# A change to a kernel

A Trainium2 kernel in Tile for eight cores. Each change is traced through the code before it is run; then its result is given, and at the end why.

## The inputs

From the reference program:

~~~python
D_MODEL = 1024
BATCH = 1
SEQ = 512
DEPTH = 1
CHUNK = 64
MEM_LEN = 256
NORM_EPS = 1e-6
GN_EPS = 1e-5
LRU_W = 512
LRU_BLOCKS = 8
LRU_BW = LRU_W // LRU_BLOCKS
CONV_W = 4
LRU_C = 8.0
CA_HEADS = 8
CA_HD = 64
CA_PREV = 8
CA_BAND = (CA_PREV + 1) * CHUNK
REL_CLIP = 128
RET_HEADS = 8
RET_HD = 64
RET_VD = 64
DIFF_HEADS = 4
DIFF_HD = 64
DIFF_VD = 2 * DIFF_HD
Q_BLOCK = 128
MX_HEADS = 4
MX_HD = 128
N_GROUPS = 4
EXP_PER_GROUP = 8
N_EXPERTS = N_GROUPS * EXP_PER_GROUP
TOP_K = 2
D_EXPERT = 512
MOE_BLOCK = 256
N_BRANCH = 4
BRANCH_W = 512
SPLIT_WIDTHS = (
    LRU_W, LRU_W,
    CA_HEADS * CA_HD, CA_HEADS * CA_HD, CA_HEADS * CA_HD,
    RET_HEADS * RET_HD, RET_HEADS * RET_HD, RET_HEADS * RET_VD, RET_HEADS * RET_VD,
    DIFF_HEADS * 2 * DIFF_HD, DIFF_HEADS * 2 * DIFF_HD, DIFF_HEADS * DIFF_VD,
    N_BRANCH * D_MODEL,
)
IN_COLS = sum(SPLIT_WIDTHS)
kernel_name = "hybrid_lru_chunkattn_retention_diffattn_hmoe"
~~~

The reference program's inputs, by name, type and shape, before any split over the cores:

~~~text
x: bfloat16 [1, 512, 1024]
mem: bfloat16 [1, 256, 1024]
norm_mix: bfloat16 [1, 1024]
w_in: bfloat16 [1, 1024, 10240]
conv_w: bfloat16 [1, 4, 512]
conv_b: bfloat16 [1, 512]
lru_wa: bfloat16 [1, 8, 64, 64]
lru_ba: bfloat16 [1, 512]
lru_wx: bfloat16 [1, 8, 64, 64]
lru_bx: bfloat16 [1, 512]
lru_lambda: bfloat16 [1, 512]
ca_rel_bias: bfloat16 [1, 8, 257]
diff_lambda: bfloat16 [1, 4, 64]
diff_subln: bfloat16 [1, 128]
w_branch: bfloat16 [1, 4, 512, 1024]
w_out: bfloat16 [1, 1024, 1024]
norm_mem: bfloat16 [1, 1024]
mem_norm: bfloat16 [1024]
w_mq: bfloat16 [1, 1024, 512]
w_mk: bfloat16 [1, 1024, 512]
w_mv: bfloat16 [1, 1024, 512]
w_mo: bfloat16 [1, 512, 1024]
norm_ffn: bfloat16 [1, 1024]
w_group: bfloat16 [1, 1024, 4]
b_group: bfloat16 [1, 4]
w_router: bfloat16 [1, 1024, 32]
b_router: bfloat16 [1, 32]
w1: bfloat16 [1, 32, 1024, 512]
w3: bfloat16 [1, 32, 1024, 512]
w2: bfloat16 [1, 32, 512, 1024]
final_norm: bfloat16 [1024]
~~~

## The kernel

This version passes the check below. Parts that the changes do not touch are left out, as marked.

~~~python
import numpy as np
import ml_dtypes
import concourse.bass as bass
from concourse import mybir
BF = mybir.dt.bfloat16
FH = mybir.dt.float16
F32 = mybir.dt.float32
U32 = mybir.dt.uint32
ALU = mybir.AluOpType
ACT = mybir.ActivationFunctionType
AX = mybir.AxisListType
ALLC = ("core_a", "core_b", "hbm")
GROUPS = [list(range(8))]
NEG = -1.0e30
CAP = 72
LOW = min(CAP, 64)
PAIR = 128
NXB = -(-(512 - LOW) // LOW)
def input_shard_spec():
    return {
        "conv_w": (None, None, ALLC),
        "conv_b": (None, ALLC),
# ... lines 23 to 56 left out
def kernel(tc, ins, outs):
    nc = tc.nc
    cb_d, dec_d, pc_d = _consts(nc)
    V, S, G, PE = nc.vector, nc.scalar, nc.gpsimd, nc.tensor
    mm = PE.matmul
    def stt(out, in0, scalar, in1, op0, op1, **kw):
        return V.scalar_tensor_tensor(out, in0, scalar, in1, op0, op1, **kw)
    with tc.sbuf_pool(name="base", bufs=1) as base, \
         tc.sbuf_pool(name="arena", bufs=1) as ar, \
         tc.psum_pool(name="ps", bufs=6) as pp:
        def ps(shape, dt=F32):
            return pp.tile(shape, dt, tag="ps", bufs=6, name="ps")
        def warm(n):
            pw = ps([128, 512])
            for _ in range(n):
                mm(pw[:], wz[:, 0:128], wz[:])
        def T(shape, dt, name):
            return base.tile(shape, dt, name=name)
        KB = 1024
        class Region:
            def __init__(self, start, size):
                self.start, self.end, self.cur = start, start + size, start
            def __call__(self, shape, dt, name, bufs=1, tag=None):
                n = int(np.prod(shape[1:])) * mybir.dt.size(dt)
                n = (n + 31) // 32 * 32
                o = self.cur
                self.cur += n * bufs
                assert self.cur <= self.end, (name, self.cur, self.end)
                return ar.tile(shape, dt, name=name, tag=tag or name, bufs=bufs, offset=o)
        RB = Region(0, 64 * KB)
# ... lines 87 to 92 left out
        ew = [None] * 4
        mo = None
        def load_expert(reg, e, a=None):
            a = a or reg([128, 8, 1024], BF, f"w13_{e}")
            c = reg([128, 4, 1024], BF, f"w2_{e}")
            nc.sync.dma_start(out=a[:, :, 0:512], in_=ins["w1"][0, e].rearrange("(k p) n -> p k n", p=128))
            nc.sync.dma_start(out=a[:, :, 512:1024], in_=ins["w3"][0, e].rearrange("(k p) n -> p k n", p=128))
            nc.sync.dma_start(out=c[:], in_=ins["w2"][0, e].rearrange("(k p) n -> p k n", p=128))
            ew[e] = (a, c)
        cb = T([128, 1152], BF, "cb")
        ident, jrev, abase = cb[:, 0:128], cb[:, 128:256], cb[:, 256:768]
# ... lines 104 to 118 left out
        id2 = T([128, 128], BF, "id2")
        wz = T([128, 512], FH, "wz")
        onesf = T([64, 128], F32, "onesf")
        junk = T([128, 2], F32, "junk")
        lg = T([128, 40], F32, "lg")
        thr = T([128, 16], F32, "thr")
        it32 = T([128, 96], F32, "it32")
        ith = T([128, 4, CAP], FH, "ith")
        sy = T([128, 8, 3, 64], FH, "sy")
        sg = T([128, 8, 4, 64], FH, "sg")
# ... lines 129 to 132 left out
        G_MEM, G_FFN, G_FIN = 0, 8, 16
        CB, CS = 64 * KB, 100 * KB
        if True:
            RX = Region(CB, 16 * KB)
            R1 = Region(CB + 16 * KB, CS - 16 * KB)
            RL = Region(CB, 16 * KB)
            Q = R1
            ET = mybir.EngineType
            mo = tc.manual_schedule(engines={ET.SP, ET.Activation, ET.DVE, ET.PE})
            mo.__enter__()
            ms = tc.manual_schedule(engines={ET.Pool})
            ms.__enter__()
            hi64 = slice(64, 128)
            xin = RX([128, 4, 1024], BF, "xin")
            for t in range(4):
# ... lines 148 to 154 left out
            nc.scalar.dma_start(out=pmix[:], in_=ins["norm_mix"][0].rearrange("(a b) -> a b", a=8))
            nc.scalar.dma_start(out=lamc[hi64], in_=ins["lru_lambda"][0].unsqueeze(1))
            for i, nm in enumerate(("conv_b", "lru_ba", "lru_bx")):
                nc.sync.dma_start(out=prow[29 + i:30 + i, 64:128], in_=ins[nm][:, :])
            nc.sync.dma_start(out=prow[25:29, 64:128], in_=ins["conv_w"][0])
            nc.sync.dma_start(out=cb[:, 128:1152], in_=cb_d[:, 128:1152])
            pid = nc.sync.partition_id()
            V.memset(wz[:], 0.0)
            V.memset(mh[:], -0.5)
            V.memset(onesf[:], 1.0)
            V.memset(junk[:], 1.0)
            for i in range(18):
                pw = ps([128, 512])
                mm(pw[:], wz[:, 0:128], wz[:])
            cq = Q([128, 512], FH, "cq")
            ck = Q([128, 512], FH, "ck")
# ... lines 171 to 188 left out
            G.dma_start(out=wlr[64:128, 1, 64:128], in_=ins["lru_wx"][0, 0])
            for i, nm in enumerate(("norm_mem", "norm_ffn")):
                G.dma_start(out=prow[8 * i:8 * i + 8, :], in_=ins[nm][0].rearrange("(a b) -> a b", a=8))
            G.dma_start(out=prow[16:24, :], in_=ins["final_norm"][:].rearrange("(a b) -> a b", a=8))
            G.dma_start(out=prow[24:25, :], in_=ins["diff_subln"][:, :])
            frd = nc.dram_tensor("frow_d", [640], BF)
            off = dict(ax=0, ag=512, bq=1024, bk=1536, bv=2048, cq=2560, ck=3072, cv=3584, cg=4096, dq=4608, dk=5120, dv=5632, g=6144)
            def wsl(start, n):
                return ins["w_in"][0, :, bass.ds(start, n)].rearrange("(k p) n -> p k n", p=128)
            brev = Q([128, 512], BF, "brev")
            w1t = Q([128, 8, 128], BF, "wi1")
# ... lines 200 to 204 left out
            def load2(wt, lo, hi):
                nc.sync.dma_start(out=wt[:, :, 0:64], in_=wsl(pid * 64 + off[lo], 64))
                nc.sync.dma_start(out=wt[:, :, 64:128], in_=wsl(pid * 64 + off[hi], 64))
            nc.sync.dma_start(out=pc[:], in_=pc_d[bass.ds(pid, 1)].rearrange("a p c -> (a p) c"))
            load2(w3t, "bq", "dq")
            load2(w4t, "bk", "dk")
# ... lines 211 to 216 left out
            def rstd_pow(out, ssum, n, eps):
                t = base.tile(list(ssum.shape), F32, tag="rsm", bufs=4, name="rsm")
                V.tensor_scalar(t[:], ssum, 1.0 / n, eps, ALU.mult, ALU.add)
                G.tensor_tensor(out, t[:], mh[0:ssum.shape[0], 0:ssum.shape[1]], ALU.pow)
# ... lines 221 to 223 left out
            for t in range(4):
                if t % 2 == 1:
                    S.activation(xn[:, t], xin[:, t], ACT.Square, accum_out=ssx[:, t:t + 1])
                else:
                    stt(xn[:, t], xin[:, t], 1.0, xin[:, t], ALU.mult, ALU.mult, accum_out=ssx[:, t:t + 1])
            V.tensor_copy(identh[:], ident)
            V.tensor_scalar(id2[:], ident, 2.0, None, ALU.mult)
            ptm = ps([128, 8], BF)
            PE.transpose(ptm[:], pmix[:], ident[0:8, 0:8])
            for h in range(2):
                rstd_pow(rx[:, 2 * h:2 * h + 2], ssx[:, 2 * h:2 * h + 2], 1024.0, 1e-6)
# ... lines 235 to 238 left out
            G.tensor_copy(frow[:, 0:384], rel[:, 256:257].to_broadcast([1, 384]))
            rev = bass.AP(tensor=rel[:].tensor, offset=rel[:, 256:257].offset, ap=[rel[:].ap[0], (-1, 257)])
            G.tensor_copy(frow[:, 383:640], rev)
            G.dma_start(out=frd[:].unsqueeze(0), in_=frow[:])
            mmem = Q([128, 8], BF, "mmem")
            G.dma_start(out=mmem[:], in_=ins["mem_norm"][:].rearrange("(p k) -> p k", k=8))
# ... lines 245 to 248 left out
            G.dma_start(out=wrt[:, :, 4:36], in_=ins["w_router"][0].rearrange("(k p) n -> p k n", p=128))
            nc.sync.dma_start(out=brev[:], in_=bass.AP(tensor=frd, offset=0, ap=[(1, 128), (1, 512)]))
            nc.sync.dma_start(out=wgt[:], in_=wsl(pid * 512 + off["g"], 512))
            dec = Q([128, 512], F32, "dec")
# ... lines 253 to 258 left out
            nc.sync.dma_start(out=wmv[:], in_=ins["w_mv"][0].rearrange("(p k) n -> p k n", k=8))
            nc.sync.dma_start(out=xmy[:], in_=ins["x"][0, bass.ds(pid * 64, 64), :])
            wb = ins["w_branch"][0]
            nc.sync.dma_start(out=wab[0:64], in_=wb[1].rearrange("(r p) n -> p r n", p=64))
# ... lines 263 to 270 left out
            for t in range(4):
                for k in range(8):
                    PE.transpose(pts[k // 2][:, k % 2, 128 * t:128 * t + 128], xn[:, t, 128 * k:128 * k + 128], identh[:])
            for k in range(8):
                if k in (2, 3, 6):
                    S.activation(hT[:, k], pts[k // 2][:, k % 2], ACT.Copy, scale=gmix[:, k:k + 1])
                else:
                    V.tensor_scalar(hT[:, k], pts[k // 2][:, k % 2], gmix[:, k:k + 1], None, ALU.mult)
            def proj(wt):
                p = ps([128, 512])
                for k in range(8):
                    mm(p[:], wt[:, k], hT[:, k], start=(k == 0), stop=(k == 7))
                return p
            islope = Q([128, 128], BF, "islope")
            dcw = Q([128, 4, 128], FH, "dcw")
            vv = Q([128, 4, 256], FH, "vv")
            def s8(ap):
                return ap.rearrange("p (s c) -> p s c", s=8)
            p = proj(w3t)
            S.mul(bq[0:64], p[0:64], 0.125)
            V.tensor_scalar(dq[hi64], p[hi64], 0.125, None, ALU.mult)
            V.tensor_scalar(islope[:], ident, pc[:, 0:1], None, ALU.mult)
            p = proj(w4t)
            S.copy(bdk[:], p[:])
            def params():
                pt = ps([128, 48], BF)
                PE.transpose(pt[:], prow[:], ident[0:48, 0:48])
                V.tensor_copy(prm[:], pt[:])
                V.tensor_scalar(lr[hi64, 6:8], prm[hi64, 30:32], 0.5, None, ALU.mult)
                for j in range(4):
                    V.tensor_scalar(dcw[:, j], ident, prm[:, 25 + j:26 + j], None, ALU.mult)
                V.tensor_scalar(sub8[:], prm[:, 24:25], 0.8, None, ALU.mult)
            nsp = lr[hi64, 5:6]
            sp_ = Q([128, 8], F32, "sp_")
            def lc(i):
                return sp_[hi64, i:i + 1]
            def f_sp0():
                stt(lc(0), lamc[hi64], -1.0, lamc[hi64], ALU.mult, ALU.min)
                S.activation(lc(1), lc(0), ACT.Exp)
                V.tensor_scalar(lr[hi64, 3:4], lamc[hi64], -1.0, 0.0, ALU.mult, ALU.max)
            def f_sp1():
                V.tensor_scalar(lc(2), lc(1), 2.0, None, ALU.add)
                V.reciprocal(lc(3), lc(2))
                stt(lc(4), lc(1), 2.0, lc(3), ALU.mult, ALU.mult)
                S.activation(lc(5), lc(4), ACT.Exp)
                V.tensor_scalar(lc(6), lc(1), 1.0, None, ALU.add)
            def f_sp2():
                V.tensor_tensor(lc(2), lc(6), lc(5), ALU.add)
                V.tensor_tensor(lc(0), lc(6), lc(5), ALU.subtract)
                V.reciprocal(lc(3), lc(2))
                V.tensor_tensor(lc(0), lc(0), lc(3), ALU.mult)
                stt(lc(4), lc(0), 2.0, lc(4), ALU.mult, ALU.add)
            def f_sp3():
                V.tensor_tensor(lr[hi64, 4:5], lc(4), lr[hi64, 3:4], ALU.add)
                V.tensor_scalar(nsp, lr[hi64, 4:5], -4.0, None, ALU.mult)
            def f_p1():
                p = proj(w1t)
                S.copy(xr[hi64, 3:515], p[hi64])
                V.tensor_copy(cq[0:64], p[0:64])
            cgt = Q([128, 4, 64], F32, "cgt")
            cgs = Q([128, 4, 64], F32, "cgs")
            def f_v(t):
                p = ps([128, 320])
                for k in range(8):
                    mm(p[:], hT[:, k, 128 * t:128 * t + 128], wvt[:, k], start=(k == 0), stop=(k == 7))
                if t % 2 == 0:
                    S.copy(vv[:, t], p[:, 0:256])
                else:
                    V.tensor_copy(vv[:, t], p[:, 0:256])
                S.activation(cgt[:, t], p[:, 256:320], ACT.Tanh, scale=0.5)
                stt(cgs[:, t], cgt[:, t], 1.0, p[:, 256:320], ALU.add, ALU.mult)
            def f_conv():
                p = ps([128, 512])
                for j in range(4):
                    mm(p[:], dcw[:, j], xr[:, j:j + 512], start=(j == 0), stop=(j == 3))
                S.activation(xc[hi64], p[hi64], ACT.Identity, bias=prm[hi64, 29:30])
# ... lines 347 to 351 left out
            def f_lru1():
                pr, pi = ps([128, 512]), ps([128, 512])
                mm(pr[:], wlr[:, 0], xc[:])
                mm(pi[:], wlr[:, 1], xc[:])
                S.activation(tr[hi64], pr[hi64], ACT.Tanh, bias=lr[hi64, 6:7], scale=0.5)
                S.activation(ti[hi64], pi[hi64], ACT.Tanh, bias=lr[hi64, 7:8], scale=0.5)
            def f_lru2():
                S.activation(av[hi64], tr[hi64], ACT.Exp, bias=nsp, scale=nsp)
                S.activation(tt_[hi64], tr[hi64], ACT.Tanh, bias=nsp, scale=nsp)
                S.activation(tr[hi64], av[hi64], ACT.Square)
                stt(cv[hi64], ti[hi64], 1.0, xc[hi64], ALU.add, ALU.mult)
            def f_lru3():
                stt(tt_[hi64], tr[hi64], 1.0, tt_[hi64], ALU.add, ALU.mult)
            def f_lru4():
                S.activation(tr[hi64], tt_[hi64], ACT.Sqrt, scale=-0.25)
            def f_lru5():
                V.tensor_tensor(cv2[hi64], cv[hi64], tr[hi64], ALU.mult)
            def f_lru6():
                V.tensor_tensor_scan(hs[hi64], av[hi64], cv2[hi64], 0.0, ALU.mult, ALU.add)
            def f_lru7():
                stt(sy[hi64, :, 0, :], s8(hs[hi64]), 0.5, s8(g1[hi64]), ALU.mult, ALU.mult)
            def f_p2():
                p = proj(w2t)
                V.tensor_copy(xg[hi64], p[hi64])
                S.mul(ck[0:64], p[0:64], 0.125)
                G.tensor_tensor(g1[hi64], xg[hi64], xg[hi64], ALU.mult)
                G.tensor_scalar(g2[hi64], g1[hi64], 0.044715, 1.0, ALU.mult, ALU.add)
                G.tensor_tensor(g1[hi64], g2[hi64], xg[hi64], ALU.mult)
            def f_gelu():
                S.activation(g2[hi64], g1[hi64], ACT.Tanh, scale=0.7978845608028654)
            def f_gelu2():
                stt(g1[hi64], g2[hi64], 1.0, xg[hi64], ALU.add, ALU.mult)
            def f_gate(j):
                p = ps([128, 512])
                for k in range(8):
                    mm(p[:], wgt[:, k, 128 * j:128 * j + 128], hT[:, k], start=(k == 0), stop=(k == 7))
                S.activation(sg[:, :, j, :], s8(p[:]), ACT.Tanh, scale=0.5)
# ... lines 389 to 394 left out
            def A1(n):
                w, i = tiles[n]
                nk = 128 * (i + 1)
                if i == 3:
                    pos[w] = pp.tile([128, 512], F32, tag="ac", bufs=2, name="ac")
                qt, bl, br = (bq, jrev, brev[:]) if w == 0 else (dq, islope[:], abase)
                sp = ps([128, 512])
                mm(sp[:, 0:nk], qt[:, 128 * i:128 * i + 128], bdk[:, 0:nk], start=True, stop=False)
                mm(sp[:, 0:nk], bl, br[:, 512 - nk:512], start=False, stop=True)
                V.tensor_reduce(sts[n][:, 0:1], sp[:, 0:nk], axis=AX.X, op=ALU.max, negate=True)
                S.activation(pes[n % 3][:, 0:nk], sp[:, 0:nk], ACT.Exp, bias=sts[n][:, 0:1], accum_out=sts[n][:, 1:2])
            def A2(n):
                nk = 128 * (tiles[n][1] + 1)
                V.reciprocal(sts[n][:, 2:3], sts[n][:, 1:2])
                V.tensor_scalar(pns[n % 3][:, 0:nk], pes[n % 3][:, 0:nk], sts[n][:, 2:3], None, ALU.mult)
            def B(n):
                w, i = tiles[n]
                nk = 128 * (i + 1)
                ptp = ps([128, 512], FH)
                for kb in range(i + 1):
                    PE.transpose(ptp[:, 128 * kb:128 * kb + 128], pns[n % 3][:, 128 * kb:128 * kb + 128], identh[:])
                if n in (0, 4, 5, 6):
                    S.copy(pTs[n % 3][:, 0:nk], ptp[:, 0:nk])
                else:
                    V.tensor_copy(pTs[n % 3][:, 0:nk], ptp[:, 0:nk])
            def C(n):
                w, i = tiles[n]
                for kb in range(i + 1):
                    lv = vv[:, kb, 0:128] if w == 0 else vv[:, kb, 128:256]
                    mm(pos[w][:, 128 * i:128 * i + 128], lv, pTs[n % 3][:, 128 * kb:128 * kb + 128], start=(kb == 0), stop=(kb == i))
                if i == 0:
                    if w == 0:
                        S.copy(sy[0:64, :, 0, :], s8(pos[w][0:64]))
                    else:
                        S.copy(sy[:, :, 2, :], s8(pos[w][:]))
            sd = Q([128, 4, 512], FH, "sd")
            dtab = dec
            on0 = Q([128, 4, 64], F32, "on0")
            on = Q([128, 4, 2, 64], FH, "on")
            def f_ret1(kb):
                nq = 512 - 128 * kb
                sp = ps([128, 512])
                mm(sp[:, 0:nq], ck[:, 128 * kb:128 * kb + 128], cq[:, 128 * kb:512])
                V.tensor_tensor(sd[:, kb, 0:nq], sp[:, 0:nq], dtab[:, 0:nq], ALU.mult)
            def f_ret2():
# ... lines 440 to 452 left out
                G.tensor_tensor(rc[:], rct[:], mh[:, 0:4], ALU.pow)
                return po, ba, rc
            def f_ret2b(po, ba, rc):
                nmr = Q([128, 4], F32, "nmr")
                stt(nmr[:], ba[:, :, 0], -1.0, rc[:], ALU.mult, ALU.mult)
                for i in range(4):
                    S.activation(on0[:, i], po[:, i], ACT.Identity, bias=nmr[:, i:i + 1], scale=rc[:, i:i + 1])
            def f_ret2c():
                for d in range(2):
                    stt(on[:, :, d], on0[:], 0.5, cgs[:], ALU.mult, ALU.mult)
            def f_ret3():
                ptp = ps([128, 512], FH)
                for i in range(4):
                    PE.transpose(ptp[:, 128 * i:128 * i + 128], on[:, i].rearrange("p a b -> p (a b)"), identh[:])
                V.tensor_copy(sy[:, :, 1, :], s8(ptp[:]))
            msm = Q([128, 2], F32, "msm")
# ... lines 469 to 471 left out
            def f_mem1():
                S.activation(mT[:].rearrange("p a b -> p (a b)"), memt[:], ACT.Square, accum_out=msm[:, 0:1])
                rstd_pow(msm[:, 1:2], msm[:, 0:1], 1024.0, 1e-6)
                V.tensor_copy(mmf[:], mmem[:])
            def f_mem2a():
                V.tensor_scalar(memn, memt[:], msm[:, 1:2], None, ALU.mult)
            def f_mem2b():
                for kh in range(2):
                    pt = ps([128, 4, 128], FH)
                    for k4 in range(4):
                        PE.transpose(pt[:, k4], memn.rearrange("p (c k) -> p k c", k=8)[:, 4 * kh + k4], identh[:])
                    V.tensor_tensor(mT[:, 4 * kh:4 * kh + 4], pt[:], mmf[:, 4 * kh:4 * kh + 4].unsqueeze(2).to_broadcast([128, 4, 128]), ALU.mult)
            def f_mem3():
                pk = ps([128, 2, 128])
                for k in range(8):
                    mm(pk[:, 0], wmk[:, k], mT[:, k], start=(k == 0), stop=(k == 7))
                for k in range(8):
                    mm(pk[:, 1], mT[:, k], wmv[:, k], start=(k == 0), stop=(k == 7))
                S.copy(skv[:].rearrange("p (a b) -> p a b", a=2), pk[:])
            def f_x():
                pt = ps([128, 8, 64], BF)
                for k in range(8):
                    PE.transpose(pt[:, k], xmy[:, 128 * k:128 * k + 128], ident[0:64, 0:64])
                S.copy(xT[:], pt[:])
            dl = Q([128, 8], F32, "dl")
            dlt = Q([128, 64], F32, "dlt")
            def f_dlam1():
                for i in range(2):
                    stt(dlt[:], dlam[:, 2 * i], 1.0, dlam[:, 2 * i + 1], ALU.mult, ALU.mult, accum_out=dl[:, i:i + 1])
                S.activation(dl[:, 2:4], dl[:, 0:2], ACT.Exp)
            def f_dlam2():
                V.tensor_sub(dl[:, 4:5], dl[:, 3:4], dl[:, 2:3])
                V.tensor_scalar(nlam[:], dl[:, 4:5], 0.2, None, ALU.subtract)
# ... lines 505 to 526 left out
        with tc.collective(replica_groups=GROUPS, shared_outs=[ry[:], rg[:], rkv[:]], sems=3) as cc:
            s1, s2, s3 = cc.sems
            cc.remote_dma_broadcast_einops(ry[:], sy[:], remote_sem=s3, rearrange="R p S j c -> S p R j c")
            f_gate(3)
            S.copy(wmo[0:1, 0, 0:1], ident[0:1, 0:1])
            V.memset(lg[:], NEG)
            G.iota(thr[:], pattern=[[LOW, 16]], base=0, channel_multiplier=0, allow_small_or_imprecise_dtypes=True)
            G.iota(it32[:], pattern=[[1, 96]], base=0, channel_multiplier=0, allow_small_or_imprecise_dtypes=True)
            for e in range(4):
                V.tensor_scalar(ith[:, e], it32[:, 0:CAP], -1.0 if e % 2 else 1.0, float(CAP) if e % 2 else 1.0, ALU.mult, ALU.add)
            wmqh = wmq[:].bitcast(FH)
            for k in range(8):
# ... lines 539 to 544 left out
            RE = Region(CB, 16 * KB)
            E2 = Region(CB + 40 * KB, 24 * KB)
            R2 = Region(CB + 64 * KB, 27 * KB)
            Q = RE
            load_expert(Region(CB + 16 * KB, 24 * KB), 1)
            E3 = Region(0, 24 * KB)
            def fl(t):
                return t[:].rearrange("p a b -> p (a b)")
            def gk(b):
                return rg[:, 2 * b:2 * b + 2].rearrange("p r j c -> p (r j c)")
            ryv = ry[:].rearrange("p (h m) j c -> p h m j c", m=2)
            od = Q([128, 4, 64], F32, "od")
# ... lines 557 to 564 left out
            def ab(d):
                ds_ = slice(128 * d, 128 * d + 128)
                for r in range(8):
                    mm(pb[:, d], wab[0:64, r, ds_], ry[0:64, r, 0, :], start=(r == 0), stop=(r == 7))
                    mm(pa[:, d], wab[hi64, r, ds_], ry[hi64, r, 0, :], start=(r == 0), stop=(r == 7))
# ... lines 570 to 580 left out
            rd = Q([64, 4, 64], F32, "rd")
            V.tensor_tensor(rd[:], ident[0:64, 0:64].unsqueeze(1).to_broadcast([64, 4, 64]), sv[:].unsqueeze(2).to_broadcast([64, 4, 64]), ALU.mult)
        if True:
            prd = ps([128, 256])
# ... lines 585 to 592 left out
            po = [pp.tile([128, 4, 64], F32, tag="ac", bufs=2, name="ac") for _ in range(2)]
# ... lines 594 to 604 left out
            Q = R2
# ... lines 606 to 608 left out
            for d in range(8):
                pz = po[d // 4][:, d % 4]
                mm(pz, id2[:], xT[:, d], start=True, stop=False)
                for k in range(8):
                    mm(pz, wout[:, k, 128 * d:128 * d + 128], mg[:, k], start=False, stop=(k == 7))
            S.mul(x1h[:, 0:4], po[0][:], 0.5)
            V.tensor_scalar(x1h[:, 4:8], po[1][:], 0.5, None, ALU.mult)
# ... lines 616 to 619 left out
            def gain(col):
                return prm[:, col:col + 8].unsqueeze(2).to_broadcast([128, 8, 64])
            def norm_sums(sq):
                pn_ = ps([128, 1])
                for hh in range(2):
                    for d in range(8):
                        mm(pn_[64 * hh:64 * hh + 64, :], sq[:, d], ones[:, 0:1], start=(d == 0), stop=(d == 7))
                return pn_
            pq = ps([128, 4, 64])
            for h in range(4):
# ... lines 630 to 642 left out
            px = [pp.tile([128, 4, 64], F32, tag="ac", bufs=2, name="ac") for _ in range(2)]
# ... lines 644 to 650 left out
            for hh in range(2):
                V.reciprocal(sm[:, 6 + hh:7 + hh], sm[:, 4 + hh:5 + hh])
                V.tensor_scalar(pmn[:, hh], pm[:, hh], sm[:, 6 + hh:7 + hh], None, ALU.mult)
                for mb in range(2):
                    PE.transpose(ptm[:, 2 * hh + mb], pmn[:, hh, 128 * mb:128 * mb + 128], identh[:])
            S.copy(pmT[:, 0:2], ptm[:, 0:2])
            V.tensor_copy(pmT[:, 2:4], ptm[:, 2:4])
            pom = ps([128, 4, 64])
# ... lines 659 to 661 left out
            om = Q([128, 4, 64], FH, "om")
            S.copy(om[:], pom[:])
            x2 = Q([128, 8, 64], F32, "x2")
            xh = Q([128, 8, 64], FH, "xh")
# ... lines 666 to 668 left out
            for d in range(8):
                pz = px[d // 4][:, d % 4]
                mm(pz, identh[:], x1h[:, d], start=True, stop=False)
                mm(pz, identh[:], x1l[:, d], start=False, stop=False)
                for k in range(4):
                    mm(pz, wmo[:, k, 128 * d:128 * d + 128], om[:, k], start=False, stop=(k == 3))
            def gainh(col, hh):
                return prm[:, col + 4 * hh:col + 4 * hh + 4].unsqueeze(2).to_broadcast([128, 4, 64])
            for hh in range(2):
                h4 = slice(4 * hh, 4 * hh + 4)
                S.copy(x2[:, h4], px[hh][:])
                S.activation(sq2[:, h4], x2[:, h4], ACT.Square)
                V.tensor_tensor(xh[:, h4], x2[:, h4], gainh(G_FFN, hh), ALU.mult)
            for hh in range(2):
                h4 = slice(4 * hh, 4 * hh + 4)
                V.tensor_tensor(xg2[:, h4], x2[:, h4], gainh(G_FFN, hh), ALU.mult)
                if hh == 0:
# ... lines 686 to 688 left out
            for d in range(8):
                PE.transpose(ptt[64 * (d // 4):64 * (d // 4) + 64, d % 4], xh[:, d], identh[:])
            r2 = Q([128, 1], F32, "n2r")
            rstd_pow(r2[:], pn2[:], 1024.0, 1e-6)
# ... lines 693 to 696 left out
            for hh in range(2):
                for d in range(8):
                    mm(plg[64 * hh:64 * hh + 64], xh[:, d], wrt[:, d], start=(d == 0), stop=False)
                for d in range(8):
                    mm(plg[64 * hh:64 * hh + 64], xl[:, d], wrt[:, d], start=False, stop=(d == 7))
            rT = Q([128, 8, 512], FH, "rT")
            rW = Q([128, 8, 4], F32, "rW")
            rM = Q([128, 8, 4], BF, "rM")
# ... lines 705 to 718 left out
            el = Q([128, 4, 8], F32, "el")
            V.tensor_tensor(el[:], lg[:, 8:40].rearrange("p (g e) -> p g e", g=4), ngm[:].unsqueeze(2).to_broadcast([128, 4, 8]), ALU.add)
            em = Q([128, 8], F32, "em")
            ei = Q([128, 8], U32, "ei")
            elf = el[:].rearrange("p g e -> p (g e)")
            V.max(em[:], elf)
            V.max_index(ei[:], em[:], elf)
            wv = Q([128, 6], F32, "wv")
            V.tensor_sub(wv[:, 0:1], em[:, 1:2], em[:, 0:1])
            S.activation(wv[:, 1:2], wv[:, 0:1], ACT.Exp)
            S.activation(junk[:, 0:1], junk[:, 1:2], ACT.Silu)
            eif = Q([128, 2], F32, "eif")
            V.tensor_copy(eif[:], ei[:, 0:2])
            sM = Q([128, 32], BF, "sM")
            sM1 = Q([128, 32], F32, "sM1")
            V.tensor_scalar(sM1[:], it32[:, 0:32], eif[:, 0:1], None, ALU.is_equal)
            stt(sM[:], it32[:, 0:32], eif[:, 1:2], sM1[:], ALU.is_equal, ALU.add)
            stt(wv[:, 2:3], wv[:, 1:2], 1.0, ng[:, 1:2], ALU.add, ALU.mult)
            V.reciprocal(wv[:, 3:4], wv[:, 2:3])
            V.tensor_tensor(wv[:, 4:5], wv[:, 3:4], wv[:, 1:2], ALU.mult)
            sW = Q([128, 32], F32, "sW")
            sW1 = Q([128, 32], F32, "sW1")
            V.tensor_scalar(sW1[:], it32[:, 0:32], eif[:, 0:1], wv[:, 3:4], ALU.is_equal, ALU.mult)
            V.tensor_scalar(sW[:], it32[:, 0:32], eif[:, 1:2], wv[:, 4:5], ALU.is_equal, ALU.mult)
            V.tensor_add(sW[:], sW[:], sW1[:])
            w13_2 = E2([128, 8, 1024], BF, "w13_2")
            V.tensor_copy(w13_2[0:1, 0, 0:1], sW[0:1, 0:1])
            load_expert(E2, 2, w13_2)
            load_expert(E3, 3)
            warm(10)
            with tc.collective(replica_groups=GROUPS, shared_outs=[rT[:], rM[:], rW[:]], sems=3) as cc:
                s1, s2, s3 = cc.sems
                cc.remote_dma_broadcast_einops(rT[:], tS[:], remote_sem=s1, repeat="R p f -> S p R f")
                cc.remote_dma_broadcast_einops(rM[:], sM[:].rearrange("p (s g) -> p s g", s=8), remote_sem=s2, rearrange="R p S g -> S p R g")
                cc.remote_dma_broadcast_einops(rW[:], sW[:].rearrange("p (s g) -> p s g", s=8), remote_sem=s3, rearrange="R p S g -> S p R g")
                cc.wait_inc(s2, 16, acquire=[rM[:]])
                cc.wait_inc(s1, 16, acquire=[rT[:]])
                cc.wait_inc(s3, 16, acquire=[rW[:]])
            Q = Region(24 * KB, 32 * KB)
            R3 = Region(CB + 16 * KB, 24 * KB)
            R4 = Region(CB + 40 * KB, 24 * KB)
            ovf = Region(56 * KB, 8 * KB)([128, 8, 8, 64], FH, "ovf")
            for d in range(8):
                S.copy(ovf[:, d].rearrange("p s c -> p (s c)"), wz[:])
            msk = rM
            pcnt = ps([128, 4])
            for r in range(8):
                mm(pcnt[:], blk, msk[:, r], start=(r == 0), stop=(r == 7))
            ppos = ps([128, 8, 4])
            mm(ppos[:], tri, msk[:], start=True, stop=False)
            for r in range(7):
                mm(ppos[:, r + 1:8], blk, msk[:, r].unsqueeze(1).to_broadcast([128, 7 - r, 4]), start=False, stop=(r == 6))
            slot = Q([128, 8, 4], FH, "slot")
            smn = Q([128, 8, 4], FH, "smn")
            cnt = Q([128, 2, 2], F32, "cnt")
            lim = Q([128, 2, 2], F32, "lim")
            oh = Q([128, 8, 4, CAP], FH, "oh")
            xe = Q([128, 8, 4 * CAP], FH, "xe")
            def onehot(o, it, sl, r, rows=slice(0, 128)):
                V.tensor_tensor(o[rows, r], it[rows], sl[rows, r].unsqueeze(2).to_broadcast([rows.stop - rows.start, 4, CAP]), ALU.is_equal)
            V.tensor_copy(cnt[:], pcnt[:].rearrange("p (a b) -> p a b", a=2))
            stt(slot[:], ppos[:], 1.0, msk[:], ALU.add, ALU.mult)
            onehot(oh, ith, slot, 0)
            psum2 = Q([128, 2], F32, "psum2")
            V.tensor_tensor(psum2[:], cnt[:, :, 0], cnt[:, :, 1], ALU.add)
            V.tensor_scalar(psum2[:], psum2[:], float(PAIR), float(LOW - CAP), ALU.is_gt, ALU.mult)
            V.tensor_scalar(lim[:], psum2[:].unsqueeze(2).to_broadcast([128, 2, 2]), float(CAP), None, ALU.add)
            limv = lim[:].rearrange("p a b -> p (a b)")
            V.tensor_tensor(smn[:], slot[:], limv.unsqueeze(1).to_broadcast([128, 8, 4]), ALU.is_le)
            V.tensor_tensor(smn[:], smn[:], slot[:], ALU.mult)
            acc = [ps([128, 4 * CAP]) for _ in range(6)] + [pp.tile([128, 4 * CAP], F32, tag="ac", bufs=2, name="ac") for _ in range(2)]
            def gmm(d, r):
                mm(acc[2 * d][:], rT[0:64, r, 128 * d:128 * d + 128], oh[0:64, r].rearrange("p e c -> p (e c)"), start=(r == 0), stop=(r == 7))
                mm(acc[2 * d + 1][:], rT[hi64, r, 128 * d:128 * d + 128], oh[hi64, r].rearrange("p e c -> p (e c)"), start=(r == 0), stop=(r == 7))
            for r in range(8):
                if r > 0:
                    onehot(oh, ith, smn, r)
                for d in (3, 0, 1):
                    gmm(d, r)
            cex = Q([128, 4], F32, "cex")
# ... lines 799 to 807 left out
            V.tensor_copy(nxi[:], nxf[:])
            V.tensor_copy(rWh[:], rW[:])
            for d in (3, 0, 1):
                S.copy(xe[:, d], acc[2 * d][:])
                V.tensor_copy(xe[:, 4 + d], acc[2 * d + 1][:])
            for r in range(8):
                gmm(2, r)
            S.copy(xe[:, 2], acc[4][:])
            V.tensor_copy(xe[:, 6], acc[5][:])
            nx = nc.values_load(nxi[0:1, 0:1], min_val=0, max_val=NXB)
            ot = Q([128, 2, 512], FH, "ot")
            ye = Q([128, 2, 1024], FH, "ye")
            sls = Q([128, 8, CAP], F32, "sls")
            hds = [Q([128, 4, 128], FH, f"hd{i}") for i in range(4)]
            ohw = Q([64, 8, 2, 128], FH, "ohw")
            oht = Q([64, 8, 2, CAP], FH, "oht")
            for e in range(4):
                pad = slice(0, 128 - CAP) if e % 2 else slice(CAP, 128)
                S.copy(hds[e][:, :, pad], wz[:, 0:4 * (128 - CAP)].rearrange("p (f c) -> p f c", f=4))
            def hslot(e):
                return hds[e][:, :, 128 - CAP:128] if e % 2 else hds[e][:, :, 0:CAP]
            def f_ohw(o):
                ov_ = o[0:64].rearrange("p r (q z) c -> p r q z c", z=2)
                wv_ = rWh[0:64].rearrange("p r (q z) -> p r q z", z=2)
                def wb_(z):
                    return wv_[:, :, :, z].unsqueeze(3).to_broadcast([64, 8, 2, CAP])
                G.memset(ohw[:, :, :, CAP:128], 0.0)
                G.tensor_tensor(ohw[:, :, :, 0:CAP], ov_[:, :, :, 0], wb_(0), ALU.mult)
                G.tensor_tensor(oht[:], ov_[:, :, :, 1], wb_(1), ALU.mult)
                od_ = ohw[:, :, :, 128 - CAP:128]
                G.tensor_tensor(od_, od_, oht[:], ALU.add)
            def f_ot(q):
                pt = ps([128, 512], FH)
                for r in range(8):
                    PE.transpose(pt[:, 64 * r:64 * r + 64], ohw[:, r, q], identh[0:64, 0:64])
                S.copy(ot[:, q], pt[:])
            def f_hu(e):
                w13 = ew[e][0]
                ph_, pu = ps([128, 4, CAP]), ps([128, 4, CAP])
                cs = slice(e * CAP, e * CAP + CAP)
                for z, pz in ((0, ph_), (512, pu)):
                    for f in range(4):
                        for k in (3, 7, 0, 4, 1, 5, 2, 6):
                            mm(pz[:, f], w13[:, k, z + 128 * f:z + 128 * f + 128], xe[:, k, cs], start=(k == 3), stop=(k == 6))
                sl = sls[:, 4 * (e % 2):4 * (e % 2) + 4]
                S.activation(sl, ph_[:], ACT.Silu)
                V.tensor_tensor(hslot(e), sl, pu[:], ALU.mult)
            def f_w2(q):
                for n in range(2):
                    py = ps([128, 512])
                    for e in (2 * q, 2 * q + 1):
                        for f in range(4):
                            mm(py[:], hds[e][:, f], ew[e][1][:, f, 512 * n:512 * n + 512], start=(e % 2 == 0 and f == 0), stop=(e % 2 == 1 and f == 3))
                    if n == 0:
                        S.copy(ye[:, q, 0:512], py[:])
                    else:
                        V.tensor_copy(ye[:, q, 512:1024], py[:])
            RV = Region(CB, 16 * KB)
            oha = RV([128, 8, 4, CAP], FH, "oha")
            ohb = RV([128, 8, 4, CAP], FH, "ohb")
            xe2 = RV([128, 8, 4 * CAP], FH, "xe2")
            itx = RV([128, 4, CAP], FH, "itx")
            mo.__exit__(None, None, None)
            with tc.If(nx > 0):
                V.tensor_scalar(itx[:], ith[:], float(LOW), 1000.0, ALU.is_gt, ALU.mult)
                V.tensor_tensor(itx[:], itx[:], ith[:], ALU.add)
                V.tensor_tensor(slot[:], slot[:], limv.unsqueeze(1).to_broadcast([128, 8, 4]), ALU.subtract)
                V.memset(oha[hi64], 0.0)
                V.memset(ohb[0:64], 0.0)
                with tc.For_i(0, nx, 1):
                    for r in range(8):
                        onehot(oha, itx, slot, r, slice(0, 64))
                        onehot(ohb, itx, slot, r, hi64)
                    V.tensor_scalar(slot[:], slot[:], float(LOW), None, ALU.subtract)
                    f_ohw(oha)
                    with tc.For_i(0, 4, 1) as d:
                        a0, a1 = ps([128, 4 * CAP]), ps([128, 4 * CAP])
                        for o_, a_ in ((oha, a0), (ohb, a1)):
                            for r in range(8):
                                mm(a_[:], rT[:, r, bass.ds(d * 128, 128)], o_[:, r].rearrange("p e c -> p (e c)"), start=(r == 0), stop=(r == 7))
                        S.copy(xe2[:, bass.ds(d, 1)], a0[:].unsqueeze(1))
                        V.tensor_copy(xe2[:, bass.ds(d + 4, 1)], a1[:].unsqueeze(1))
                    for e in range(4):
                        cs = slice(e * CAP, e * CAP + CAP)
                        with tc.For_i(0, 8, 1) as z:
                            pz = ps([128, CAP])
                            for k in range(8):
                                mm(pz[:], ew[e][0][:, k, bass.ds(z * 128, 128)], xe2[:, k, cs], start=(k == 0), stop=(k == 7))
                            V.tensor_copy(sls[:, bass.ds(z, 1)], pz[:].unsqueeze(1))
                        S.activation(sls[:, 0:4], sls[:, 0:4], ACT.Silu)
                        V.tensor_tensor(hslot(e), sls[:, 0:4], sls[:, 4:8], ALU.mult)
                    for q in range(2):
                        f_ot(q)
                        with tc.For_i(0, 2, 1) as n:
                            py = ps([128, 512])
                            for e in (2 * q, 2 * q + 1):
                                for f in range(4):
                                    mm(py[:], hds[e][:, f], ew[e][1][:, f, bass.ds(n * 512, 512)], start=(e % 2 == 0 and f == 0), stop=(e % 2 == 1 and f == 3))
                            S.copy(ye[:, q, bass.ds(n * 512, 512)], py[:])
                    with tc.For_i(0, 8, 1) as d:
                        p = ps([128, 512])
                        for q in range(2):
                            mm(p[:], ye[:, q, bass.ds(d * 128, 128)], ot[:, q], start=(q == 0), stop=(q == 1))
                        od_ = ovf[:, bass.ds(d, 1)].rearrange("p d s c -> p (d s c)")
                        V.tensor_tensor(od_, p[:], od_, ALU.add)
            mo = tc.manual_schedule(engines={ET.SP, ET.Activation, ET.DVE, ET.PE})
            mo.__enter__()
            f_ohw(oh)
            f_hu(0)
            f_hu(1)
            f_hu(2)
            f_w2(0)
            f_hu(3)
            f_ot(0)
            f_ot(1)
            f_w2(1)
            R6 = Region(0, 24 * KB)
            szs = [R6([128, 8, 4, 64], FH, f"sz{i}") for i in range(2)]
            rzs = [R3([128, 8, 4, 64], FH, f"rz{i}") for i in range(2)]
            x3s = [R3([128, 4, 64], F32, f"x3{i}") for i in range(2)]
            sq3s = [R3([128, 4, 64], BF, f"sq3{i}") for i in range(2)]
            xfs = [R3([128, 4, 64], FH, f"xf{i}") for i in range(2)]
            fSs = [R3([128, 256], FH, f"fS{i}") for i in range(2)]
            r3 = R3([128, 1], F32, "n3r")
            rFs = [R4([128, 8, 256], FH, f"rF{i}") for i in range(2)]
            rR = R4([128, 8, 1], F32, "rR")
            oF = R4([128, 8, 512], BF, "oF")
            parts = [(0, 1, 4, 5), (2, 3, 6, 7)]
            def hqj(ap, q):
                return ap.rearrange("p (h q j) c -> p h q j c", h=2, q=2)[:, :, q]
            with tc.collective(replica_groups=GROUPS, shared_outs=[rzs[0][:], rzs[1][:], rFs[0][:], rFs[1][:], rR[:]], sems=5) as cc:
                for q in range(2):
                    for i, d in enumerate(parts[q]):
                        p = ps([128, 512])
                        for e in range(2):
                            mm(p[:], ye[:, e, 128 * d:128 * d + 128], ot[:, e], start=(e == 0), stop=(e == 1))
                        V.tensor_tensor(szs[q][:, :, i, :], p[:].rearrange("p (s c) -> p s c", s=8), ovf[:, d], ALU.add)
                    cc.remote_dma_broadcast_einops(rzs[q][:], szs[q][:], remote_sem=cc.sems[q], rearrange="R p S d c -> S p R d c")
                for q in range(2):
                    cc.wait_inc(cc.sems[q], 16, acquire=[rzs[q][:]])
                    p = ps([128, 256])
                    for r in range(8):
                        mm(p[:], identh[:], rzs[q][:, r].rearrange("p d c -> p (d c)"), start=(r == 0), stop=(r == 7))
                    V.tensor_tensor(x3s[q][:].rearrange("p (h j) c -> p h j c", h=2), p[:].rearrange("p (h j c) -> p h j c", h=2, j=2), hqj(x2[:], q), ALU.add)
                    V.tensor_tensor(xfs[q][:].rearrange("p (h j) c -> p h j c", h=2), x3s[q][:].rearrange("p (h j) c -> p h j c", h=2),
                                    prm[:, G_FIN:G_FIN + 8].rearrange("p (h q j) -> p h q j", h=2, q=2)[:, :, q].unsqueeze(3).to_broadcast([128, 2, 2, 64]), ALU.mult)
                    S.activation(sq3s[q][:], x3s[q][:], ACT.Square)
                    ptf = ps([128, 2, 128], FH)
                    for j in range(2):
                        for h in range(2):
                            PE.transpose(ptf[64 * h:64 * h + 64, j], xfs[q][:, 2 * h + j], identh[:])
                    V.tensor_copy(fSs[q][:], ptf[:].rearrange("p a b -> p (a b)"))
                    cc.remote_dma_broadcast_einops(rFs[q][:], fSs[q][:], remote_sem=cc.sems[2 + q], repeat="R p f -> S p R f")
                pn3 = ps([128, 1])
                for hh in range(2):
                    for q in range(2):
                        for i in range(4):
                            mm(pn3[64 * hh:64 * hh + 64, :], sq3s[q][:, i], ones[:, 0:1], start=(q == 0 and i == 0), stop=(q == 1 and i == 3))
                rstd_pow(r3[:], pn3[:], 1024.0, 1e-6)
                cc.remote_dma_broadcast_einops(rR[:], r3[:], remote_sem=cc.sems[4], repeat="R p f -> S p R f")
                cc.wait_inc(cc.sems[2], 16, acquire=[rFs[0][:]])
                cc.wait_inc(cc.sems[3], 16, acquire=[rFs[1][:]])
                cc.wait_inc(cc.sems[4], 16, acquire=[rR[:]])
            ov = outs[0][0].rearrange("(r p) (h f) -> h p r f", p=64, h=2)
            k = 0
            for r0, r1 in ((0, 2), (2, 4), (4, 8)):
                for r in range(r0, r1):
                    for q in range(2):
                        o = oF[:, r, 256 * q:256 * q + 256]
                        if k % 3 == 2:
                            S.activation(o, rFs[q][:, r], ACT.Copy, scale=rR[:, r])
                        else:
                            V.tensor_scalar(o, rFs[q][:, r], rR[:, r], None, ALU.mult)
                        k += 1
                for h in range(2):
                    nc.sync.dma_start(out=ov[h, :, r0:r1], in_=oF[64 * h:64 * h + 64, r0:r1])
        mo.__exit__(None, None, None)
~~~

## The check

Each version is built for the chip and then run in the instruction-level simulator with its race detector on. The run must end, and the outputs must be finite and agree with the reference within bounds. A version can fail by a data race, a semaphore race, a deadlock, NaN or inf, wrong values, a read of memory that it has not written, or a refusal by the build. The simulator fills memory that was never written with NaN and refuses most reads of bytes that still belong to an earlier tile. Tile gives a tile its slot at its first write; tiles of one tag take their slots in the order in which the code first writes them, while other ready work may be reordered; a deadlock over slots is found when the kernel is built.

## Change 1, to the kernel above

~~~diff
--- before.py
+++ after.py
@@ -758,8 +758,6 @@
             R3 = Region(CB + 16 * KB, 24 * KB)
             R4 = Region(CB + 40 * KB, 24 * KB)
             ovf = Region(56 * KB, 8 * KB)([128, 8, 8, 64], FH, "ovf")
-            for d in range(8):
-                S.copy(ovf[:, d].rearrange("p s c -> p (s c)"), wz[:])
             msk = rM
             pcnt = ps([128, 4])
             for r in range(8):
@@ -841,7 +839,7 @@
                 for r in range(8):
                     PE.transpose(pt[:, 64 * r:64 * r + 64], ohw[:, r, q], identh[0:64, 0:64])
                 S.copy(ot[:, q], pt[:])
-            def f_hu(e):
+            def f_hu(e, xe):
                 w13 = ew[e][0]
                 ph_, pu = ps([128, 4, CAP]), ps([128, 4, CAP])
                 cs = slice(e * CAP, e * CAP + CAP)
@@ -862,67 +860,69 @@
                         S.copy(ye[:, q, 0:512], py[:])
                     else:
                         V.tensor_copy(ye[:, q, 512:1024], py[:])
+            R6 = Region(0, 24 * KB)
+            szs = [R6([128, 8, 4, 64], FH, f"sz{i}") for i in range(2)]
+            parts = [(0, 1, 4, 5), (2, 3, 6, 7)]
+            def f_experts(oh, xe):
+                f_ohw(oh)
+                f_hu(0, xe)
+                f_hu(1, xe)
+                f_hu(2, xe)
+                f_w2(0)
+                f_hu(3, xe)
+                f_ot(0)
+                f_ot(1)
+                f_w2(1)
+            def f_comb(d):
+                p = ps([128, 512])
+                for q in range(2):
+                    mm(p[:], ye[:, q, 128 * d:128 * d + 128], ot[:, q], start=(q == 0), stop=(q == 1))
+                return p
+            def sched():
+                return tc.manual_schedule(engines={ET.SP, ET.Activation, ET.DVE, ET.PE})
             RV = Region(CB, 16 * KB)
-            oha = RV([128, 8, 4, CAP], FH, "oha")
-            ohb = RV([128, 8, 4, CAP], FH, "ohb")
+            oh2 = RV([128, 8, 4, CAP], FH, "oh2")
             xe2 = RV([128, 8, 4 * CAP], FH, "xe2")
             itx = RV([128, 4, CAP], FH, "itx")
             mo.__exit__(None, None, None)
-            with tc.If(nx > 0):
+            with tc.If(nx > 0, preferred_fallthrough_block=False) as cond:
+                for d in range(8):
+                    S.copy(ovf[:, d].rearrange("p s c -> p (s c)"), wz[:])
                 V.tensor_scalar(itx[:], ith[:], float(LOW), 1000.0, ALU.is_gt, ALU.mult)
                 V.tensor_tensor(itx[:], itx[:], ith[:], ALU.add)
                 V.tensor_tensor(slot[:], slot[:], limv.unsqueeze(1).to_broadcast([128, 8, 4]), ALU.subtract)
-                V.memset(oha[hi64], 0.0)
-                V.memset(ohb[0:64], 0.0)
                 with tc.For_i(0, nx, 1):
                     for r in range(8):
-                        onehot(oha, itx, slot, r, slice(0, 64))
-                        onehot(ohb, itx, slot, r, hi64)
+                        onehot(oh2, itx, slot, r)
                     V.tensor_scalar(slot[:], slot[:], float(LOW), None, ALU.subtract)
-                    f_ohw(oha)
-                    with tc.For_i(0, 4, 1) as d:
+                    for d in range(4):
                         a0, a1 = ps([128, 4 * CAP]), ps([128, 4 * CAP])
-                        for o_, a_ in ((oha, a0), (ohb, a1)):
-                            for r in range(8):
-                                mm(a_[:], rT[:, r, bass.ds(d * 128, 128)], o_[:, r].rearrange("p e c -> p (e c)"), start=(r == 0), stop=(r == 7))
-                        S.copy(xe2[:, bass.ds(d, 1)], a0[:].unsqueeze(1))
-                        V.tensor_copy(xe2[:, bass.ds(d + 4, 1)], a1[:].unsqueeze(1))
-                    for e in range(4):
-                        cs = slice(e * CAP, e * CAP + CAP)
-                        with tc.For_i(0, 8, 1) as z:
-                            pz = ps([128, CAP])
-                            for k in range(8):
-                                mm(pz[:], ew[e][0][:, k, bass.ds(z * 128, 128)], xe2[:, k, cs], start=(k == 0), stop=(k == 7))
-                            V.tensor_copy(sls[:, bass.ds(z, 1)], pz[:].unsqueeze(1))
-                        S.activation(sls[:, 0:4], sls[:, 0:4], ACT.Silu)
-                        V.tensor_tensor(hslot(e), sls[:, 0:4], sls[:, 4:8], ALU.mult)
+                        for r in range(8):
+                            mm(a0[:], rT[0:64, r, 128 * d:128 * d + 128], oh2[0:64, r].rearrange("p e c -> p (e c)"), start=(r == 0), stop=(r == 7))
+                            mm(a1[:], rT[hi64, r, 128 * d:128 * d + 128], oh2[hi64, r].rearrange("p e c -> p (e c)"), start=(r == 0), stop=(r == 7))
+                        S.copy(xe2[:, d], a0[:])
+                        V.tensor_copy(xe2[:, 4 + d], a1[:])
+                    f_experts(oh2, xe2)
+                    for d in range(8):
+                        p = f_comb(d)
+                        V.tensor_tensor(ovf[:, d], p[:].rearrange("p (s c) -> p s c", s=8), ovf[:, d], ALU.add)
+                with sched():
+                    f_experts(oh, xe)
                     for q in range(2):
-                        f_ot(q)
-                        with tc.For_i(0, 2, 1) as n:
-                            py = ps([128, 512])
-                            for e in (2 * q, 2 * q + 1):
-                                for f in range(4):
-                                    mm(py[:], hds[e][:, f], ew[e][1][:, f, bass.ds(n * 512, 512)], start=(e % 2 == 0 and f == 0), stop=(e % 2 == 1 and f == 3))
-                            S.copy(ye[:, q, bass.ds(n * 512, 512)], py[:])
-                    with tc.For_i(0, 8, 1) as d:
-                        p = ps([128, 512])
-                        for q in range(2):
-                            mm(p[:], ye[:, q, bass.ds(d * 128, 128)], ot[:, q], start=(q == 0), stop=(q == 1))
-                        od_ = ovf[:, bass.ds(d, 1)].rearrange("p d s c -> p (d s c)")
-                        V.tensor_tensor(od_, p[:], od_, ALU.add)
-            mo = tc.manual_schedule(engines={ET.SP, ET.Activation, ET.DVE, ET.PE})
+                        for i, d in enumerate(parts[q]):
+                            V.tensor_tensor(szs[q][:, :, i, :], f_comb(d)[:].rearrange("p (s c) -> p s c", s=8), ovf[:, d], ALU.add)
+            with cond.Else():
+                with sched():
+                    f_experts(oh, xe)
+                    for q in range(2):
+                        for i, d in enumerate(parts[q]):
+                            pv = f_comb(d)[:].rearrange("p (s c) -> p s c", s=8)
+                            if i % 2 == 0:
+                                V.tensor_copy(szs[q][:, :, i, :], pv)
+                            else:
+                                S.copy(szs[q][:, :, i, :], pv)
+            mo = sched()
             mo.__enter__()
-            f_ohw(oh)
-            f_hu(0)
-            f_hu(1)
-            f_hu(2)
-            f_w2(0)
-            f_hu(3)
-            f_ot(0)
-            f_ot(1)
-            f_w2(1)
-            R6 = Region(0, 24 * KB)
-            szs = [R6([128, 8, 4, 64], FH, f"sz{i}") for i in range(2)]
             rzs = [R3([128, 8, 4, 64], FH, f"rz{i}") for i in range(2)]
             x3s = [R3([128, 4, 64], F32, f"x3{i}") for i in range(2)]
             sq3s = [R3([128, 4, 64], BF, f"sq3{i}") for i in range(2)]
@@ -932,16 +932,10 @@
             rFs = [R4([128, 8, 256], FH, f"rF{i}") for i in range(2)]
             rR = R4([128, 8, 1], F32, "rR")
             oF = R4([128, 8, 512], BF, "oF")
-            parts = [(0, 1, 4, 5), (2, 3, 6, 7)]
             def hqj(ap, q):
                 return ap.rearrange("p (h q j) c -> p h q j c", h=2, q=2)[:, :, q]
             with tc.collective(replica_groups=GROUPS, shared_outs=[rzs[0][:], rzs[1][:], rFs[0][:], rFs[1][:], rR[:]], sems=5) as cc:
                 for q in range(2):
-                    for i, d in enumerate(parts[q]):
-                        p = ps([128, 512])
-                        for e in range(2):
-                            mm(p[:], ye[:, e, 128 * d:128 * d + 128], ot[:, e], start=(e == 0), stop=(e == 1))
-                        V.tensor_tensor(szs[q][:, :, i, :], p[:].rearrange("p (s c) -> p s c", s=8), ovf[:, d], ALU.add)
                     cc.remote_dma_broadcast_einops(rzs[q][:], szs[q][:], remote_sem=cc.sems[q], rearrange="R p S d c -> S p R d c")
                 for q in range(2):
                     cc.wait_inc(cc.sems[q], 16, acquire=[rzs[q][:]])
~~~

### Trace

1. The diff, hunk by hunk.
 - The eight `S.copy(ovf[:, d] ..., wz[:])` clears leave the straight-line code (ovf: arena bytes 56 to 64 KB).
 - `f_hu` takes `xe` as an argument.
 - `R6` and `szs` move up, with no write at that point. `parts` moves up too, and `f_experts`, `f_comb` and `sched` are added. `oha` and `ohb` become one `oh2` at the start of RV, and `xe2` and `itx` slide down.
 - The If clears ovf, runs the overflow rounds with static loops, then runs the main experts and writes `szs` with the ovf add.
 - A new Else runs the main experts and writes `szs` by plain copies on V and S.
 - After the branches the straight-line expert calls are gone, the collective no longer computes `szs`, and it broadcasts them directly.

2. ovf clears. Could ovf be read unwritten? Readers of `ovf[:, d]` are the add in the For_i and the add into `szs`, both inside the If. The clear there covers d = 0..7, each [128, 512] FH. Else never reads ovf. On either path each read has a writer, so this closes.

3. RV layout. `oh2` is 8*4*72*2 = 4608 B, `xe2` is 8*288*2 = 4608 B, `itx` is 4*72*2 = 576 B. The sum is 9792 B against 16384. The older RE tiles in those bytes are not read by any printed line after this point.

4. One-hots and gathers. Before, each matmul contracted 128 rows with half of them zero. Now a0 contracts rows 0:64 and a1 rows 64:128 of `oh2`. `onehot(oh2, itx, slot, r)` writes all 128 rows for r = 0..7 before use. Trip d = 0 uses rT columns 0:128, d = 3 uses 384:512; outputs are [128, 288] F32 = 1152 B, within one bank.
 The two row groups interleave over r. Do they share a bank? The Trainium skill's PSUM page warns that different row tiles may not write the same bank at once. a0 and a1 are separate `ps` tiles, and PSUM tiles are padded to a bank, so the banks differ. The sums equal the old ones, since the dropped terms were zeros.

5. Overflow experts, values. `f_experts(oh2, xe2)` calls `f_ohw(oh2)`, which reads rows 0:64, as it did with `oha`. `f_hu(e, xe2)` writes `hslot(e)`; the padding of `hds` was zeroed earlier and is untouched. `f_w2(0)` reads hds 0 and 1, `f_w2(1)` reads hds 2 and 3 after `f_hu(3)`. `f_comb(d)` for d = 0..7 adds into `ovf[:, d]`. The main round then overwrites ohw, hds, ye and ot in program order, with dependencies tracked per tile. Values agree.

6. PSUM slots in the branches. The tag `ps` has 6 slots. `f_hu` takes two, both read by S and V at once; `f_w2`, `f_ot` and `f_comb` take one each, drained by the next copy. At most two tiles are needed together to progress. No cycle arises here.

7. Operands. `S.copy(szs..., pv)` and `V.tensor_copy` read F32 PSUM and write FH SBUF, which both engines may do. `f_comb(d)[:]` plus ovf has one PSUM input. The `szs` index i covers 0..3 for each q, and parts hold all of 0..7, so both branches fill sz0 and sz1 completely.

8. Bytes of `szs`. `R6 = Region(0, 24 * KB)`; each sz is 8*4*64*2 = 4096 B, so sz0 is bytes 0..4095 and sz1 is 4096..8191 of the arena. `E3 = Region(0, 24 * KB)` with `load_expert(E3, 3)` allocates first `a` = w13_3, 8*1024*2 = 16384 B, bytes 0..16383, then w2_3 at 16384..24575. Both sz tiles therefore lie inside w13_3. In the old code the only order was: f_hu(3) for the last time, then, in the collective, the first write of sz0. What is the order now?

9. Accessors of w13_3 in code order:
 - three DMA loads into expert 3's tiles, two of them into w13_3;
 - in the If: `f_hu(3, xe2)` inside the For_i, then `f_hu(3, xe)` under `sched()`;
 - in the If: `V.tensor_tensor(szs[q][:, :, i, :], ...)`, the first write of sz0 and sz1;
 - in the Else: `f_hu(3, xe)`, reading `ew[3][0]`, again w13_3;
 - in the Else: the copies into szs.
 So the code's first write of sz0 stands before a later read of w13_3.

10. Does run-time exclusivity of the branches rescue this? On the chip one path runs, and on each path f_hu(3) precedes szs. But slots are handed out at build, over the traced instructions. A tile's release depends on all its accessors, and one accessor of w13_3 is in the Else. sz0 needs bytes 0..4095 at its first write, in the If body. That body is scheduled as one discrete unit, and nothing of the Else can be pulled into it or ahead of it. Thus sz0 waits for the release of w13_3, that waits for the Else's matmuls, and those come after the If body that holds the sz0 write. This is a cycle unless the builder makes releases per branch, which no printed line requests.

11. The same test for other arena tiles. oh2, xe2, itx and ovf are first written in the If over tiles not accessed by printed lines in either branch. rzs, x3s, sq3s, xfs, fSs (R3, over expert 1) and rFs, rR, oF (R4, over expert 2) are first written after both branches, when experts 1 and 2 have no accessor left. Only szs over expert 3 has the pattern.

12. Collective. The broadcast of `rzs[q]` reads `szs[q]`, written in both branches before it. Semaphores are the same five with the same waits of 16, and no removed line carried an explicit wait. The matching and count of increments are unchanged.

13. Weighing. Arithmetic, operand and written-data checks close. The remaining fault is sz0 and sz1 taking bytes 0..8191 in the If while w13_3 in those bytes is still to be read in the Else. It does not depend on nx or on scheduling, and would be met while slots are assigned at build. The forecast is a slot deadlock; what could overturn it is a builder that treats the two branches as alternatives when it releases tiles.

Verdict before the run: it deadlocks (chance of passing: 27 in 100).

### Result

The version deadlocked.

~~~text
concourse.bass_interp.DeadlockException: Deadlock detected!
Tile sz0_1604 (needed by I-2432, InstTensorTensor from kernel.py::913) is waiting for a slot of tag 'sz0' (without tag= or offset=, a tile's tag is its name) of pool 'arena' (bufs=1); live tiles on the bytes of that tag's free slots: w13_3_1420.
Tile ps_2453 (needed by I-2454, InstMatmult from kernel.py::879) is waiting for a slot of tag 'ps' (without tag= or offset=, a tile's tag is its name) of pool 'ps' (bufs=6); all of that tag's slots are held by ps_2429, ps_2433, ps_2437, ps_2441, ps_2445, ps_2449.
If the tiles on a line above must be live at the same time, raise bufs= for their tag or give some of them another tag.
If tiles on the same bytes must be live at the same time, give one of them other bytes, for example with offset= or a larger ring window.
Core 0, ins I-2436, InstTensorTensor from kernel.py::913 deadlocked waiting for instruction I-2432, InstTensorTensor from kernel.py::913 to start in instruction I-2436
Core 0, ins I-2440, InstTensorTensor from kernel.py::913 deadlocked waiting for instruction I-2436, InstTensorTensor from kernel.py::913 to start in instruction I-2440
Core 0, ins I-2455, InstMatmult from kernel.py::879 deadlocked waiting for instruction I-2454, InstMatmult from kernel.py::879 to start in instruction I-2455
Core 0, ins I-2456, InstTensorTensor from kernel.py::913 deadlocked waiting for instruction I-2455, InstMatmult from kernel.py::879 to complete in instruction I-2456
Core 0, ins I-2458, InstMatmult from kernel.py::879 deadlocked waiting for instruction I-2455, InstMatmult from kernel.py::879 to start in instruction I-2458
Core 0, ins I-2458, InstMatmult from kernel.py::879 deadlock
~~~

## Trying a fix

Steps 8 to 10 found it: `sz0_1604`, first written by I-2432 (line 913), waits for `w13_3_1420`. `ps_2453` is a consequence: six combine outputs hold all slots behind blocked adds. `szs` needs bytes no Else reader holds; `ovf`'s 8192 qualify. The message is cut at its end.

~~~diff
--- before.py
+++ after.py
@@ -758,5 +758,4 @@
             R3 = Region(CB + 16 * KB, 24 * KB)
             R4 = Region(CB + 40 * KB, 24 * KB)
-            ovf = Region(56 * KB, 8 * KB)([128, 8, 8, 64], FH, "ovf")
             msk = rM
             pcnt = ps([128, 4])
@@ -861,5 +860,5 @@
                     else:
                         V.tensor_copy(ye[:, q, 512:1024], py[:])
-            R6 = Region(0, 24 * KB)
+            R6 = Region(56 * KB, 8 * KB)
             szs = [R6([128, 8, 4, 64], FH, f"sz{i}") for i in range(2)]
             parts = [(0, 1, 4, 5), (2, 3, 6, 7)]
@@ -887,6 +886,7 @@
             mo.__exit__(None, None, None)
             with tc.If(nx > 0, preferred_fallthrough_block=False) as cond:
-                for d in range(8):
-                    S.copy(ovf[:, d].rearrange("p s c -> p (s c)"), wz[:])
+                for q in range(2):
+                    for i in range(4):
+                        S.copy(szs[q][:, :, i, :], wz[:].rearrange("p (s c) -> p s c", s=8))
                 V.tensor_scalar(itx[:], ith[:], float(LOW), 1000.0, ALU.is_gt, ALU.mult)
                 V.tensor_tensor(itx[:], itx[:], ith[:], ALU.add)
@@ -904,12 +904,13 @@
                         V.tensor_copy(xe2[:, 4 + d], a1[:])
                     f_experts(oh2, xe2)
-                    for d in range(8):
-                        p = f_comb(d)
-                        V.tensor_tensor(ovf[:, d], p[:].rearrange("p (s c) -> p s c", s=8), ovf[:, d], ALU.add)
+                    for q in range(2):
+                        for i, d in enumerate(parts[q]):
+                            p = f_comb(d)
+                            V.tensor_tensor(szs[q][:, :, i, :], p[:].rearrange("p (s c) -> p s c", s=8), szs[q][:, :, i, :], ALU.add)
                 with sched():
                     f_experts(oh, xe)
                     for q in range(2):
                         for i, d in enumerate(parts[q]):
-                            V.tensor_tensor(szs[q][:, :, i, :], f_comb(d)[:].rearrange("p (s c) -> p s c", s=8), ovf[:, d], ALU.add)
+                            V.tensor_tensor(szs[q][:, :, i, :], f_comb(d)[:].rearrange("p (s c) -> p s c", s=8), szs[q][:, :, i, :], ALU.add)
             with cond.Else():
                 with sched():
~~~

Two tiles of 4096 bytes fill `Region(56 * KB, 8 * KB)` exactly and no longer touch expert 3. The If clears all eight slices, accumulates into them and adds the main part with the same FH roundings; the Else overwrites all eight. The adds can run, so `ps` drains. The remaining risk is a tile first written in the If and rewritten in the Else, or a later fault that the deadlock hid. Chance of passing: 77 in 100.

The patched version passed the check.

The run confirms that `szs` on the old `ovf` bytes ends the deadlock and keeps the values within bounds; the patched version was not run on a chip. The patch cures the fault. Both arms and the conditional clears stay. It gives up the separate `ovf` tile: the overflow sum now builds up in the send tiles, in their order. No hunk was tested alone.

## Why change 1 failed

The deciding rule comes from the way Tile builds a kernel: a tile's release depends on all its accessors in the traced code, those in an arm that will not run included, and an If body is scheduled as one unit. A tile that takes its bytes in the If therefore cannot wait for a reader in the Else.

Before the change the same overlap was safe, because every read of w13_3 stood in the code before the first write of sz0, which lay outside any branch.

On a chip. The build stops while the instructions are being ordered, so no program exists and nothing reaches a chip.

The trace in hindsight. The forecast was right. Step 10 decided it, on the bytes of step 8 and the accessor order of step 9.

Step 6 has two false phrases. "both read by S and V at once": S reads `ph_`, V reads `pu`, and V needs `sl` from S first. "drained by the next copy": in the If, `f_comb` is drained by `V.tensor_tensor`, the instruction that blocks, so six `ps` tiles pile up. Its conclusion still fits, since the `ps` wait is only a consequence.

On the open doubt of steps 10 and 13, whether the two branches are treated as alternatives when tiles are released, the message shows only that w13_3 is still live when sz0 needs its slot. Until the run, that point rested on a guess about the builder. Step 11 partly rested on left-out lines.

To carry over. When work moves into If and Else arms, check each tile first written in either arm against the tiles written before the If on the same bytes: if one is still accessed in either arm or after the join, the build cannot release it in time, although only one arm runs.
